# A change to a kernel

A Trainium2 kernel in Tile. Each change is traced through the code before it is run; then its result is given, and at the end why.

## The reference

~~~python
import numpy as np
def setup_inputs():
    batch, seq, dim = 32, 1024, 2048
    return {
        "grad_output": np.random.randn(batch, seq, dim).astype(np.float32),
    }
def reference(grad_output: np.ndarray) -> np.ndarray:
    return np.sum(grad_output, axis=(0, 1)).astype(np.float32)
import numpy as _np_drawn
_drawn = setup_inputs
def setup_inputs():
    _np_drawn.random.seed(23049383)
    return _drawn()
~~~

## The kernel

This version passes the check below.

~~~python
from contextlib import ExitStack
import concourse.bass as bass
import concourse.tile as tile
from concourse import bass_utils, mybir
from concourse._compat import with_exitstack
P = 128
SLOTS = 3
TILE = 8
TILES = 30
WIDE = 4
DIRECT = 13
LAST = (1, 1)
LOOPS = 9
LANES = 4
FILLER = 256
LEFT = ((0, 512, 1), (512, 512, 2), (1024, 512, 3))
RIGHT = ((1536, 256, 0), (1792, 256, 1))
@with_exitstack
def kernel_body(
    ctx: ExitStack,
    tc: tile.TileContext,
    grad_output: bass.AP,
    out: bass.AP,
):
    nc = tc.nc
    fp32 = mybir.dt.float32
    D = out.shape[-1]
    flat = grad_output.rearrange("b s d -> (b s) d")
    R = flat.shape[0]
    assert (1 + TILE * TILES + DIRECT + sum(LAST)) * P == R
    assert TILES == SLOTS * (LOOPS + 1) and (DIRECT - 1) % LANES == 0
    const_pool = ctx.enter_context(tc.tile_pool(name="const", bufs=1))
    psum_pool = ctx.enter_context(tc.tile_pool(name="psum", bufs=1, space=bass.MemoryType.PSUM))
    ring = const_pool.tile([P, SLOTS * TILE * D], fp32)
    head = const_pool.tile([P, D], fp32)
    ones = const_pool.tile([P, 1], fp32)
    warm = const_pool.tile([1, 1], fp32)
    res = head[0:1, :]
    psum = psum_pool.tile([P, 6 * 512], fp32)
    one, vec, end, used, mm, cp, done = (
        tc.alloc_semaphore(n) for n in ("one", "vec", "end", "used", "mm", "cp", "done")
    )
    head_in = tc.alloc_semaphore("head")
    slot_in = [tc.alloc_semaphore(f"slot{s}") for s in range(SLOTS)]
    row_in = [tc.alloc_semaphore(f"row{j}") for j in range(LANES + 1)]
    last_in = [tc.alloc_semaphore(f"last{i}") for i in range(2 * len(LAST))]
    def rows(at, m):
        return ring[:, at * D : (at + m) * D]
    at_row = 0
    loads = []
    def load(m, dst, lane, after=None, first=None, lo=0, hi=D):
        nonlocal at_row
        if first is None:
            first = at_row
            at_row += P * m
        src = flat[first : first + P * m].rearrange("(p m) d -> p m d", p=P)[:, :, lo:hi]
        loads.append((dst.rearrange("p (m d) -> p m d", m=m), src, lane, after))
    load(1, head[:], head_in)
    for k in range(TILES):
        s = k % SLOTS
        load(TILE, rows(s * TILE, TILE), slot_in[s], (vec, k - 2) if k >= SLOTS else None)
    load(1, rows(LANES, 1), row_in[LANES], (vec, TILES - 2))
    for i in range(DIRECT - 1):
        j = i % LANES
        load(1, rows(j, 1), row_in[j], (used, i - LANES + 1) if i >= LANES else (vec, TILES - 2))
    cut = RIGHT[0][0]
    final = []
    at = (SLOTS * TILE - WIDE) * D
    for lo, hi, pieces in ((0, cut, LEFT), (cut, D, RIGHT)):
        first = at_row
        for m in LAST:
            lane = last_in[len(final)]
            n = m * (hi - lo)
            load(m, ring[:, at : at + n], lane, (end, 1), first, lo, hi)
            final.append((at, m, lo, hi, pieces, lane))
            first += P * m
            at += n
    def issue(dst, src, lane, after):
        dma = nc.sync.dma_start(out=dst, in_=src)
        if after is not None:
            dma._wait_ge(*after)
        dma.then_inc(lane, 16)
    section = tc.tile_critical(no_gpsimd_drain=True)
    section.__enter__()
    for x in loads:
        issue(*x)
    nc.gpsimd.memset(ones[:], 1.0).then_inc(one, 1)
    def take(engine, lane):
        engine.wait_ge(lane, 16).then_inc(lane, -16)
    def vadd(at, other, n):
        return nc.vector.tensor_add(out=rows(at, n), in0=rows(at, n), in1=other)
    def settle():
        nc.vector.drain(fusable=False)
    def fold(at, n):
        return vadd(at, rows(at + n, n), n)
    def tile_sum(s):
        at, before = s * TILE, (s - 1) % SLOTS * TILE
        take(nc.vector, slot_in[s])
        settle()
        vadd(at, rows(before, WIDE), WIDE).then_inc(vec, 1)
        settle()
        return fold(at, WIDE)
    take(nc.vector, slot_in[0])
    fold(0, WIDE)
    nc.vector.wait_ge(head_in, 16)
    settle()
    vadd(0, head[:], 1)
    with nc.vector.Fori(0, LOOPS):
        for s in (1, 2, 0):
            tile_sum(s)
    tile_sum(1)
    tile_sum(2).then_inc(end, 1)
    at = (SLOTS - 1) * TILE
    settle()
    fold(at, 2)
    settle()
    fold(at, 1).then_inc(end, 1)
    sums = {}
    for b, (lo, n, g) in enumerate(LEFT + RIGHT):
        sums[lo] = psum[32 * g : 32 * g + 1, 512 * b : 512 * b + n]
    ready = {}
    def add(at, pieces, base=0, wait=None, used=None, start=False, stop=False):
        for lo, n, g in pieces:
            x = at + lo - base
            mat = nc.tensor.matmul(sums[lo], lhsT=ones[:], rhs=ring[:, x : x + n], start=start, stop=stop)
            if wait is not None:
                mat._wait_ge(*wait)
                wait = None
            if stop:
                mat.then_inc(mm, 1)
                ready[lo] = len(ready) + 1
        if used is not None:
            mat.then_inc(used, 1)
    nc.tensor.wait_ge(one, 1)
    add(LANES * D, LEFT + RIGHT, wait=(row_in[LANES], 16), start=True)
    with nc.tensor.Fori(0, (DIRECT - 1) // LANES):
        for j in range(LANES):
            take(nc.tensor, row_in[j])
            if FILLER:
                nc.tensor.matmul(
                    psum[0:1, 5 * 512 : 5 * 512 + FILLER], lhsT=ones[:], rhs=ring[:, j * D : j * D + FILLER], start=True, stop=True
                )
            add(j * D, LEFT + RIGHT, used=used)
    add((SLOTS - 1) * TILE * D, LEFT + RIGHT, wait=(end, 2))
    for f, (at, m, lo, hi, pieces, lane) in enumerate(final):
        for j in range(m):
            stop = f % len(LAST) == len(LAST) - 1 and j == m - 1
            add(at + j * (hi - lo), pieces, lo, wait=None if j else (lane, 16), stop=stop)
    nc.scalar.copy(out=warm[:], in_=ones[0:1, :])._wait_ge(one, 1)
    for k, (lo, n, g) in enumerate(LEFT + RIGHT):
        copy = nc.vector.tensor_copy if k % 2 else nc.scalar.copy
        copy(out=res[:, lo : lo + n], in_=sums[lo])._wait_ge(mm, ready[lo]).then_inc(cp, 1)
    nc.sync.dma_start(out=out[None, :], in_=res)._wait_ge(cp, len(ready)).then_inc(done, 16)
    section.__exit__(None, None, None)
    with tc.tile_critical(no_gpsimd_drain=True):
        nc.sync.wait_ge(done, 16)
_INS = ['grad_output']
_OUTS = [((2048,), 'float32')]
def kernel(**inputs):
    import numpy as _np
    import concourse.bacc as _bacc
    import concourse.tile as _tile
    from concourse import mybir as _mybir
    from concourse.bass_utils import run_bass_kernel_spmd as _run
    nc = _bacc.Bacc("TRN2", target_bir_lowering=False, num_devices=1)
    arrays, args = {}, []
    for name in _INS:
        a = _np.ascontiguousarray(inputs[name])
        if a.dtype.kind in "iu":
            a = a.astype(_np.int64)
        arrays[f"in_{name}_dram"] = a
        args.append(nc.dram_tensor(f"in_{name}_dram", a.shape, _mybir.dt.from_np(a.dtype), kind="ExternalInput").ap())
    for i, (shape, dtype) in enumerate(_OUTS):
        dt = _mybir.dt.from_np(_np.dtype(dtype))
        args.append(nc.dram_tensor(f"out_{i}_dram", shape, dt, kind="ExternalOutput").ap())
    with _tile.TileContext(nc) as tc:
        kernel_body(tc, *args)
    r = _run(nc, [arrays], core_ids=[0])
    got = tuple(r.results[0][f"out_{i}_dram"] for i in range(len(_OUTS)))
    return got[0]
~~~

## The check

Each version is built for the chip and then run in the instruction-level simulator with its race detector on. The run must end, and the outputs must be finite and agree with the reference within bounds. A version can fail by a data race, a semaphore race, a deadlock, NaN or inf, wrong values, a read of memory that it has not written, or a refusal by the build. The simulator fills memory that was never written with NaN and refuses most reads of bytes that still belong to an earlier tile. Tile gives a tile its slot at its first write; tiles of one tag take their slots in the order in which the code first writes them, while other ready work may be reordered; a deadlock over slots is found when the kernel is built.

## Change 1, to the kernel above

~~~diff
--- before.py
+++ after.py
@@ -6,15 +6,16 @@
 P = 128
 SLOTS = 3
 TILE = 8
+FIRST = 4
 TILES = 30
 WIDE = 4
-DIRECT = 13
-LAST = (1, 1)
+SINGLES = 9
+LAST = 2
 LOOPS = 9
 LANES = 4
 FILLER = 256
-LEFT = ((0, 512, 1), (512, 512, 2), (1024, 512, 3))
-RIGHT = ((1536, 256, 0), (1792, 256, 1))
+LEFT = ((0, 512, 0), (512, 512, 1), (1024, 512, 2))
+RIGHT = ((1536, 256, 2), (1792, 256, 3))
 @with_exitstack
 def kernel_body(
     ctx: ExitStack,
@@ -27,23 +28,21 @@
     D = out.shape[-1]
     flat = grad_output.rearrange("b s d -> (b s) d")
     R = flat.shape[0]
-    assert (1 + TILE * TILES + DIRECT + sum(LAST)) * P == R
-    assert TILES == SLOTS * (LOOPS + 1) and (DIRECT - 1) % LANES == 0
+    assert (1 + FIRST + TILE * TILES + SINGLES + LAST) * P == R
+    assert TILES == SLOTS * (LOOPS + 1) and SINGLES % LANES == 1
     const_pool = ctx.enter_context(tc.tile_pool(name="const", bufs=1))
     psum_pool = ctx.enter_context(tc.tile_pool(name="psum", bufs=1, space=bass.MemoryType.PSUM))
     ring = const_pool.tile([P, SLOTS * TILE * D], fp32)
     head = const_pool.tile([P, D], fp32)
     ones = const_pool.tile([P, 1], fp32)
     warm = const_pool.tile([1, 1], fp32)
-    res = head[0:1, :]
-    psum = psum_pool.tile([P, 6 * 512], fp32)
-    one, vec, end, used, mm, cp, done = (
-        tc.alloc_semaphore(n) for n in ("one", "vec", "end", "used", "mm", "cp", "done")
-    )
-    head_in = tc.alloc_semaphore("head")
+    psum = psum_pool.tile([P, 3 * 512], fp32)
+    names = ("one", "zero", "vec", "step", "used", "mm", "left", "right", "done")
+    one, zero, vec, step, used, mm, left, right, done = (tc.alloc_semaphore(n) for n in names)
     slot_in = [tc.alloc_semaphore(f"slot{s}") for s in range(SLOTS)]
     row_in = [tc.alloc_semaphore(f"row{j}") for j in range(LANES + 1)]
-    last_in = [tc.alloc_semaphore(f"last{i}") for i in range(2 * len(LAST))]
+    last_in = [tc.alloc_semaphore(f"last{i}") for i in range(2 * LAST)]
+    head_in = tc.alloc_semaphore("head")
     def rows(at, m):
         return ring[:, at * D : (at + m) * D]
     at_row = 0
@@ -56,70 +55,78 @@
         src = flat[first : first + P * m].rearrange("(p m) d -> p m d", p=P)[:, :, lo:hi]
         loads.append((dst.rearrange("p (m d) -> p m d", m=m), src, lane, after))
     load(1, head[:], head_in)
+    load(FIRST, rows(0, FIRST), slot_in[0])
     for k in range(TILES):
-        s = k % SLOTS
-        load(TILE, rows(s * TILE, TILE), slot_in[s], (vec, k - 2) if k >= SLOTS else None)
-    load(1, rows(LANES, 1), row_in[LANES], (vec, TILES - 2))
-    for i in range(DIRECT - 1):
-        j = i % LANES
-        load(1, rows(j, 1), row_in[j], (used, i - LANES + 1) if i >= LANES else (vec, TILES - 2))
+        s = (k + 1) % SLOTS
+        load(TILE, rows(s * TILE, TILE), slot_in[s], (vec, k - 1) if k > 1 else None)
+    free = (vec, TILES - 1)
+    at = TILE
+    single_at = [at + LANES] + [at + j for j in range(LANES)]
+    for i in range(SINGLES):
+        j = 0 if i == 0 else 1 + (i - 1) % LANES
+        load(1, rows(single_at[j], 1), row_in[j], (used, i - LANES) if i > LANES else free)
+    at = (TILE + LANES + 1) * D
+    final = []
     cut = RIGHT[0][0]
-    final = []
-    at = (SLOTS * TILE - WIDE) * D
     for lo, hi, pieces in ((0, cut, LEFT), (cut, D, RIGHT)):
-        first = at_row
-        for m in LAST:
+        for j in range(LAST):
+            n = hi - lo
             lane = last_in[len(final)]
-            n = m * (hi - lo)
-            load(m, ring[:, at : at + n], lane, (end, 1), first, lo, hi)
-            final.append((at, m, lo, hi, pieces, lane))
-            first += P * m
+            load(1, ring[:, at : at + n], lane, free, at_row + j * P, lo, hi)
+            final.append((at, lo, pieces, lane, j == LAST - 1))
             at += n
-    def issue(dst, src, lane, after):
+    section = tc.tile_critical(no_gpsimd_drain=True)
+    section.__enter__()
+    for dst, src, lane, after in loads:
         dma = nc.sync.dma_start(out=dst, in_=src)
         if after is not None:
             dma._wait_ge(*after)
         dma.then_inc(lane, 16)
-    section = tc.tile_critical(no_gpsimd_drain=True)
-    section.__enter__()
-    for x in loads:
-        issue(*x)
     nc.gpsimd.memset(ones[:], 1.0).then_inc(one, 1)
     def take(engine, lane):
         engine.wait_ge(lane, 16).then_inc(lane, -16)
+    def settle():
+        nc.vector.drain(fusable=False)
     def vadd(at, other, n):
         return nc.vector.tensor_add(out=rows(at, n), in0=rows(at, n), in1=other)
-    def settle():
-        nc.vector.drain(fusable=False)
-    def fold(at, n):
-        return vadd(at, rows(at + n, n), n)
-    def tile_sum(s):
-        at, before = s * TILE, (s - 1) % SLOTS * TILE
-        take(nc.vector, slot_in[s])
-        settle()
-        vadd(at, rows(before, WIDE), WIDE).then_inc(vec, 1)
-        settle()
-        return fold(at, WIDE)
+    nc.vector.memset(psum[:, : 2 * 512], 0.0).then_inc(zero, 1)
     take(nc.vector, slot_in[0])
-    fold(0, WIDE)
     nc.vector.wait_ge(head_in, 16)
-    settle()
     vadd(0, head[:], 1)
     with nc.vector.Fori(0, LOOPS):
         for s in (1, 2, 0):
-            tile_sum(s)
-    tile_sum(1)
-    tile_sum(2).then_inc(end, 1)
-    at = (SLOTS - 1) * TILE
+            at, before = s * TILE, (s - 1) % SLOTS * TILE
+            take(nc.vector, slot_in[s])
+            settle()
+            vadd(at, rows(before, WIDE), WIDE).then_inc(vec, 1)
+            settle()
+            vadd(at, rows(at + WIDE, WIDE), WIDE)
     settle()
-    fold(at, 2)
-    settle()
-    fold(at, 1).then_inc(end, 1)
+    n_vec, n_step = TILES - SLOTS, 0
+    height = WIDE
+    for s, to in ((1, 3), (2, 2), (0, 1)):
+        at, before = s * TILE, (s - 1) % SLOTS * TILE
+        take(nc.vector, slot_in[s])
+        add = vadd(at, rows(before, height), height).then_inc(vec, 1)
+        if n_step:
+            add._wait_ge(step, n_step)
+        n_vec += 1
+        after = (vec, n_vec)
+        height = TILE
+        while height > to:
+            n = min(height // 2, height - to)
+            height -= n
+            vadd(at, rows(at + height, n), n)._wait_ge(*after).then_inc(step, 1)
+            n_step += 1
+            after = (step, n_step)
+    summed = after
     sums = {}
-    for b, (lo, n, g) in enumerate(LEFT + RIGHT):
-        sums[lo] = psum[32 * g : 32 * g + 1, 512 * b : 512 * b + n]
-    ready = {}
-    def add(at, pieces, base=0, wait=None, used=None, start=False, stop=False):
+    for bank, pieces in enumerate((LEFT, RIGHT)):
+        for lo, n, g in pieces:
+            sums[lo] = psum[32 * g : 32 * g + 1, 512 * bank : 512 * bank + n]
+    n_mm = 0
+    def add(at, pieces, base=0, wait=None, start=False, stop=False):
+        nonlocal n_mm
         for lo, n, g in pieces:
             x = at + lo - base
             mat = nc.tensor.matmul(sums[lo], lhsT=ones[:], rhs=ring[:, x : x + n], start=start, stop=stop)
@@ -128,32 +135,39 @@
                 wait = None
             if stop:
                 mat.then_inc(mm, 1)
-                ready[lo] = len(ready) + 1
-        if used is not None:
-            mat.then_inc(used, 1)
+                n_mm += 1
+        return mat
     nc.tensor.wait_ge(one, 1)
-    add(LANES * D, LEFT + RIGHT, wait=(row_in[LANES], 16), start=True)
-    with nc.tensor.Fori(0, (DIRECT - 1) // LANES):
-        for j in range(LANES):
-            take(nc.tensor, row_in[j])
+    nc.tensor.wait_ge(zero, 1)
+    add(single_at[0] * D, LEFT + RIGHT, wait=(row_in[0], 16), start=True)
+    with nc.tensor.Fori(0, (SINGLES - 1) // LANES):
+        for at, lane in zip(single_at[1:], row_in[1:]):
+            take(nc.tensor, lane)
             if FILLER:
                 nc.tensor.matmul(
-                    psum[0:1, 5 * 512 : 5 * 512 + FILLER], lhsT=ones[:], rhs=ring[:, j * D : j * D + FILLER], start=True, stop=True
+                    psum[96:97, 2 * 512 : 2 * 512 + FILLER], lhsT=ones[:], rhs=rows(at, 1)[:, :FILLER], start=True, stop=True
                 )
-            add(j * D, LEFT + RIGHT, used=used)
-    add((SLOTS - 1) * TILE * D, LEFT + RIGHT, wait=(end, 2))
-    for f, (at, m, lo, hi, pieces, lane) in enumerate(final):
-        for j in range(m):
-            stop = f % len(LAST) == len(LAST) - 1 and j == m - 1
-            add(at + j * (hi - lo), pieces, lo, wait=None if j else (lane, 16), stop=stop)
+            add(at * D, LEFT + RIGHT).then_inc(used, 1)
+    add(0, LEFT + RIGHT, wait=summed)
+    for at, lo, pieces, lane, stop in final:
+        add(at, pieces, lo, wait=(lane, 16), stop=stop)
     nc.scalar.copy(out=warm[:], in_=ones[0:1, :])._wait_ge(one, 1)
-    for k, (lo, n, g) in enumerate(LEFT + RIGHT):
-        copy = nc.vector.tensor_copy if k % 2 else nc.scalar.copy
-        copy(out=res[:, lo : lo + n], in_=sums[lo])._wait_ge(mm, ready[lo]).then_inc(cp, 1)
-    nc.sync.dma_start(out=out[None, :], in_=res)._wait_ge(cp, len(ready)).then_inc(done, 16)
+    parts = []
+    at = 2 * TILE * D
+    for bank, (pieces, copy, copied) in enumerate(((LEFT, nc.scalar.copy, left), (RIGHT, nc.vector.tensor_copy, right))):
+        n = pieces[0][1]
+        lo, hi = 32 * pieces[0][2], 32 * pieces[-1][2] + 32
+        ready = len(LEFT) if bank == 0 else n_mm
+        res = ring[lo:hi, at : at + n]
+        copy(out=res, in_=psum[lo:hi, 512 * bank : 512 * bank + n])._wait_ge(mm, ready).then_inc(copied, 1)
+        parts.append((pieces[0][0], n, len(pieces), ring[lo:hi:32, at : at + n], copied))
+        at += n
+    for lo, n, g, res, copied in parts:
+        dst = out[lo : lo + g * n].rearrange("(g n) -> g n", g=g)
+        nc.sync.dma_start(out=dst, in_=res)._wait_ge(copied, 1).then_inc(done, 16)
     section.__exit__(None, None, None)
     with tc.tile_critical(no_gpsimd_drain=True):
-        nc.sync.wait_ge(done, 16)
+        nc.sync.wait_ge(done, 32)
 _INS = ['grad_output']
 _OUTS = [((2048,), 'float32')]
 def kernel(**inputs):
~~~

### Trace

1. Hunks in order.
   - Constants: FIRST=4, SINGLES=9, LAST=2; quadrant numbers g change.
   - Setup: asserts, a three-bank psum tile, new semaphores `zero`, `step`, `left`, `right`; `end`, `cp` and the `res` view of head go.
   - Loads: a four-row load into slot 0; tile slots shift by one; singles and finals land in slot 1.
   - Vector: psum memset, loop written out, unrolled tail with `step`.
   - Tensor: waits on `zero`, filler in bank 2, `summed` wait.
   - Output: two multi-partition copies into ring, two DMAs, wait of 32.

2. Row count. 1 + 4 + 240 + 9 + 2 = 256, times 128 = 32768 = R. SINGLES % 4 = 1 and 30 = 3·10, so both asserts hold. `at_row` advances through head, FIRST, tiles and singles; both column halves of the finals read `at_row + j*P`, the last 256 rows. Every input row is read exactly once.

3. Does a tile load overwrite unread data? Tile k goes to slot (k+1)%3 and waits for `(vec, k - 1)` when k > 1. The slot's previous sum is read by tile k-2's first add, which makes vec = k-1.
   - k=2: slot 0 waits for vec 1, the add reading rows 0–3 into slot 1; the head add lies before a drain.
   - k=15: slot 1 waits for vec 14, tile 13's add, which reads rows 8–11; the fold of slot 1 precedes it behind `settle()`.
   - k=29: slot 0 waits for vec 28, the first tail add, reading rows 0–3.
   
   The count matches each time.

4. Can `slot_in[0]` be met by the wrong load? FIRST gives 16, `take` removes it, and k=2 is issued only after vec 1, later than that take. The same holds each trip, so no count reaches 32. `vadd(0, head[:], 1)` has waits for both loads; its only Vector predecessor is the PSUM memset, on other memory.

5. Tail, starting with n_vec = 27, height 4. The `settle()` before it drains the last loop fold.
   - s=1: add rows 8–11 from rows 0–3, vec 28. Fold n=4 waits for vec 28, step 1; then height 4, n=min(2,1)=1, row 8 takes row 11, step 2. Three rows, 8–10, remain.
   - s=2: add rows 16–18 from 8–10, waits for step 2, vec 29. Folds: 4 (waits vec 29, step 3), 2 (step 4). Rows 16–17 remain.
   - s=0: before = 16; add rows 0–1 from 16–17, waits for step 4, vec 30. Folds 4, 2, 1 give steps 5, 6, 7.
   
   The sum is in row 0 and `summed` = (step, 7). All eight rows of each tile enter: the height carried over covers exactly the surviving rows. The Trainium skill's Vector page warns that consecutive Vector operations do not protect a read-after-write; here each dependent operation has a semaphore wait.

6. `add` is bound to an instruction in the tail and later redefined by `def add`; no call falls between. `n_mm` exists before the nonlocal function. `add._wait_ge` follows `then_inc`, whose returned value is the instruction in the usual chaining; no printed line contradicts that.

7. Are the singles' targets free? `free` is (vec, 29). That add waits for step 2, so slot 1's folds are complete, and it is itself the last reader of rows 8–10. Singles use rows 12, 8, 9, 10, 11. Finals begin at row 13 and occupy 2·1536 + 2·512 = 4096 elements, rows 13–14. Nothing reaches slot 2 or row 0.

8. Singles' reuse: i=5 waits for used 1, set by the last matmul reading row 8 in trip one; i=8 waits for used 4. Each lane's second 16 comes after its take. Tensor needs only one, zero and row loads there, not `summed`, so the sync queue cannot wait in a circle. Two Fori trips consume i=1..8; row 12 is handled by the starting matmul.

9. PSUM groups. LEFT is in bank 0, quadrants 0, 1, 2; RIGHT is in bank 1, quadrants 2, 3. No two accumulation groups share a bank and quadrant, so each `start=True` clears only its own. The filler writes partition 96 of bank 2, columns 0–255, reading a row already taken; no one reads that bank. The tile has 3 banks, so it is in bounds.

10. Do the copies read unwritten PSUM? The left copy reads partitions 0–95 of bank 0, the right 64–127 of bank 1, though matmuls write one partition per quadrant. `nc.vector.memset(psum[:, : 2 * 512], 0.0)` writes all 128 partitions of both banks, and Tensor waits for zero. The Trainium skill's PSUM page states that the clear affects bits, not data, and that inactive partitions of a written quadrant keep their data; those stay 0.

11. Bank collision at the end? mm reaches 3 after LEFT's stopping matmuls, then 5 after RIGHT's. Scalar reads bank 0 at 3 while Tensor works in bank 1; Vector reads bank 1 at 5, with Tensor finished. Scalar and Vector hold different banks.

12. Result storage: row 16, columns 0–511 and 512–767, slot 2. Its last reader is vec 30's add, before step 7, which Tensor waits for before the final matmuls. Input and output start at partitions 0 and 64 with 96 and 64 partitions, step one row, so the engine operands are in order.

13. Output DMAs read `ring[lo:hi:32, ...]`: partitions 0, 32, 64 and 64, 96. The stride of 32 lies in dim 0, where a DMA takes its partitions. Destinations 0..1535 as 3×512 and 1536..2047 as 2×256 match the g order. Each waits for its own copy. `done` gets 16 twice and the wait is 32, met only by both in full.

14. SBUF is unchanged in size, and PSUM shrinks. No traced access lacks an order and no count is off. The riskiest new access is the 96-partition PSUM read, closed by the memset with `nc.tensor.wait_ge(zero, 1)`; the step-32 partition slice is a smaller build risk. The forecast is a pass.

Verdict before the run: it passes the check (chance of passing: 88 in 100).

### Result

The version passed the check. It also gave the right result on a Trainium2 chip.

## Why change 1 passed

A near version failed with a semaphore race:

~~~text
SemaphoreRace: DVE (I-213) increments semaphore 106:cp from 1 to 2 and is not ordered after SP (I-214)'s wait for it >= 1, which can be met by Activation (I-212) (incremented it to 1) and also by this update: on hardware the wait may pass after either.
~~~

From that version to this one:

~~~diff
--- before.py
+++ after.py
@@ -38,6 +38,6 @@
     warm = const_pool.tile([1, 1], fp32)
     psum = psum_pool.tile([P, 3 * 512], fp32)
-    names = ("one", "zero", "vec", "step", "used", "mm", "cp", "done")
-    one, zero, vec, step, used, mm, cp, done = (tc.alloc_semaphore(n) for n in names)
+    names = ("one", "zero", "vec", "step", "used", "mm", "left", "right", "done")
+    one, zero, vec, step, used, mm, left, right, done = (tc.alloc_semaphore(n) for n in names)
     slot_in = [tc.alloc_semaphore(f"slot{s}") for s in range(SLOTS)]
     row_in = [tc.alloc_semaphore(f"row{j}") for j in range(LANES + 1)]
@@ -155,15 +155,15 @@
     parts = []
     at = 2 * TILE * D
-    for bank, (pieces, copy) in enumerate(((LEFT, nc.scalar.copy), (RIGHT, nc.vector.tensor_copy))):
+    for bank, (pieces, copy, copied) in enumerate(((LEFT, nc.scalar.copy, left), (RIGHT, nc.vector.tensor_copy, right))):
         n = pieces[0][1]
         lo, hi = 32 * pieces[0][2], 32 * pieces[-1][2] + 32
         ready = len(LEFT) if bank == 0 else n_mm
         res = ring[lo:hi, at : at + n]
-        copy(out=res, in_=psum[lo:hi, 512 * bank : 512 * bank + n])._wait_ge(mm, ready).then_inc(cp, 1)
-        parts.append((pieces[0][0], n, len(pieces), ring[lo:hi:32, at : at + n]))
+        copy(out=res, in_=psum[lo:hi, 512 * bank : 512 * bank + n])._wait_ge(mm, ready).then_inc(copied, 1)
+        parts.append((pieces[0][0], n, len(pieces), ring[lo:hi:32, at : at + n], copied))
         at += n
-    for i, (lo, n, g, res) in enumerate(parts):
+    for lo, n, g, res, copied in parts:
         dst = out[lo : lo + g * n].rearrange("(g n) -> g n", g=g)
-        nc.sync.dma_start(out=dst, in_=res)._wait_ge(cp, i + 1).then_inc(done, 16)
+        nc.sync.dma_start(out=dst, in_=res)._wait_ge(copied, 1).then_inc(done, 16)
     section.__exit__(None, None, None)
     with tc.tile_critical(no_gpsimd_drain=True):
~~~

The place where the near version broke is the hand-off from the two copies to the two output DMAs. `nc.scalar.copy` and `nc.vector.tensor_copy` run on different engines. They wait for mm 3 and mm 5, and nothing orders the end of one copy against the end of the other.

In the near version both copies incremented `cp`, and the first DMA waited with `_wait_ge(cp, i + 1)`, a wait for 1. The message names this: I-214's wait for >= 1 can be met by Activation I-212, and also by DVE I-213, whose increment is not ordered after that wait. If DVE came first, the DMA could read `res` rows that Scalar had not finished writing. No chip run of the near version is shown.

The rule, from the message, is that a wait must not be one that different unordered increments can meet. Here `.then_inc(copied, 1)` uses `left` for Scalar and `right` for Vector, and each DMA has `_wait_ge(copied, 1)`, so one increment alone can meet each wait.

The kernel before the change also shared `cp` between the two engines, but its single DMA waited for `len(ready)`, 5, the total of all increments, so no partial count could release it. The final wait on `done` for 32 follows the same pattern: two DMAs give 16 each.

The trace in hindsight. Step 13 decided it: "Each waits for its own copy" is the property the near version lacked, though the step did not quote `left` and `right` or say why a shared count fails. Step 14 ranked the 96-partition PSUM read as riskiest instead.

Step 5 is false where it says "here each dependent operation has a semaphore wait": the first tail add has `n_step` 0 and no `step` wait, and its dependence on the loop's last fold is covered by `settle()`. The other counts recompute as stated: vec 28 to 30, step 7, mm 3 and 5, done 32.

The pass settles the step-32 partition slice doubted in step 14: it builds, and the chip gave the right result.

To carry over. When one output DMA is split into several that each wait for a copy on a different engine, check that each wait has its own semaphore, or waits for the full total, or that each increment it does not count is ordered after the wait or after the increments it counts.
